# A change to a kernel

A Trainium2 kernel in Tile for eight cores. Each change is traced through the code before it is run; then its result is given, and at the end why.

## The inputs

From the reference program:

~~~python
D_MODEL = 2048
BATCH = 1
SEQ = 512
DEPTH = 1
CHUNK = 64
Q_BLOCK = 128
D_MIX = D_MODEL
HGRN_WIDTH = D_MIX // 2
HGRN_DK = 128
HGRN_HEADS = HGRN_WIDTH // HGRN_DK
HGRN_DV = HGRN_WIDTH // HGRN_HEADS
FOX_WIDTH = D_MIX - HGRN_WIDTH
FOX_HEAD_DIM = 128
FOX_HEADS = FOX_WIDTH // FOX_HEAD_DIM
D_FF = ((8 * D_MODEL // 3 + 255) // 256) * 256
CONV_WIDTH = 3
EPS = 1e-6
FOX_GATE_BIAS_OFFSET = 2.0
IN_SIZES = (HGRN_HEADS * HGRN_DK, HGRN_HEADS * HGRN_DK, HGRN_WIDTH, HGRN_WIDTH,
            FOX_WIDTH, FOX_WIDTH, FOX_WIDTH, FOX_HEADS)
D_IN = sum(IN_SIZES)
kernel_name = "hymba_hgrn2_fox_convffn_block"
_drawn_inputs = setup_float32
def setup_float32(seed: int = 0) -> dict:
    key = jax.random.key(0)
    ks = jax.random.split(key, 16)
    nrm = lambda k, shape, s: jax.random.normal(k, shape, jnp.float32) * s
    return {
        'x': nrm(ks[0], (BATCH, SEQ, D_MODEL), 1.0),
        'norm1_gain': 1.0 + nrm(ks[1], (DEPTH, D_MODEL), 0.02),
        'w_in': nrm(ks[2], (DEPTH, D_MODEL, D_IN), D_MODEL ** -0.5),
        'hgrn_lb_param': nrm(ks[3], (DEPTH + 1, HGRN_HEADS * HGRN_DK), 0.5),
        'hgrn_norm_gain': 1.0 + nrm(ks[4], (DEPTH, HGRN_DV), 0.02),
        'fox_gate_bias': FOX_GATE_BIAS_OFFSET + nrm(ks[5], (DEPTH, FOX_HEADS), 0.1),
        'w_out': nrm(ks[6], (DEPTH, D_MIX, D_MODEL), D_MIX ** -0.5),
        'norm2_gain': 1.0 + nrm(ks[7], (DEPTH, D_MODEL), 0.02),
        'w_ffn_gate': nrm(ks[8], (DEPTH, D_MODEL, D_FF), D_MODEL ** -0.5),
        'w_ffn_up': nrm(ks[9], (DEPTH, D_MODEL, D_FF), D_MODEL ** -0.5),
        'ffn_conv_w': nrm(ks[10], (DEPTH, CONV_WIDTH, D_FF), CONV_WIDTH ** -0.5),
        'ffn_conv_b': nrm(ks[11], (DEPTH, D_FF), 0.02),
        'w_ffn_down': nrm(ks[12], (DEPTH, D_FF, D_MODEL), D_FF ** -0.5),
        'final_norm_gain': 1.0 + nrm(ks[13], (D_MODEL,), 0.02),
    }
def setup_float32(seed=0):
    import zlib
    import numpy as np
    out = dict(_drawn_inputs(seed))
    spreads = {}
    factors = {'norm1_gain': 2.73,
     'hgrn_norm_gain': 6.597,
     'fox_gate_bias': 3.868,
     'norm2_gain': 4.107,
     'ffn_conv_b': 6.111,
     'final_norm_gain': 2.776}
    for name, (base, spread) in spreads.items():
        noise = np.random.default_rng([zlib.crc32(name.encode()), seed]).standard_normal(out[name].shape)
        drawn = base * np.exp(spread * noise) if base else spread * noise
        out[name] = __import__('jax').numpy.asarray(drawn.astype(out[name].dtype))
    for name, factor in factors.items():
        out[name] = (out[name] * factor).astype(out[name].dtype)
    return out
def setup_inputs():
    return {k: jnp.asarray(v).astype(jnp.bfloat16) for k, v in setup_float32(0).items()}
~~~

## The kernel

This version passes the check below. Parts that the changes do not touch are left out, as marked.

~~~python
from concourse import mybir
import concourse.bass as bass
BF = mybir.dt.bfloat16
F32 = mybir.dt.float32
Alu = mybir.AluOpType
Act = mybir.ActivationFunctionType
AX = mybir.AxisListType
GROUPS = [list(range(8))]
EPS = 1e-6
BIG = float(2 ** 60)
def input_shard_spec():
    S = ("core_a", "core_b", "hbm")
    return {
        "hgrn_lb_param": (None, S),
        "fox_gate_bias": (None, S),
        "w_out": (None, None, S),
        "norm2_gain": (None, S),
        "w_ffn_gate": (None, None, S),
        "w_ffn_up": (None, None, S),
        "ffn_conv_w": (None, None, S),
        "ffn_conv_b": (None, S),
        "w_ffn_down": (None, None, S),
        "final_norm_gain": (S,),
    }
def kernel(tc, ins, outs):
    nc = tc.nc
    pe, dve, act, pool, sp = nc.tensor, nc.vector, nc.scalar, nc.gpsimd, nc.sync
    out = outs[0]
    pid = nc.sync.partition_id()
    blk, par = pid // 2, pid % 2
# ... lines 31 to 33 left out
    with main_stack:
        cst = main_stack.enter_context(tc.sbuf_pool(name="cst", bufs=1))
        wp = main_stack.enter_context(tc.sbuf_pool(name="wp", bufs=1))
        sc = main_stack.enter_context(tc.sbuf_pool(name="sc", bufs=1))
        ps_stack = ExitStack()
        psE = ps_stack.enter_context(tc.psum_pool(name="psE", bufs=1))
        early = early_stack.enter_context(tc.sbuf_pool(name="early", bufs=1))
        PSB = {"pj": 3, "hgA": 1, "hgB": 1, "po": 1, "ps": 1, "pv": 1}
        def bank(tag, name):
            return psE.tile([128, 512], F32, name=name, tag=tag, bufs=PSB[tag])
        def bankh(tag, name):
            return psE.tile([128, 1024], BF, name=name, tag=tag, bufs=PSB[tag])
        def big(name):
            return psA.tile([128, 512], F32, name=name, tag="big", bufs=5)
        def small(name):
            return psA.tile([128, 512], F32, name=name, tag="small", bufs=3)
        ident = cst.tile([128, 128], BF, name="ident")
        identf = cst.tile([128, 128], F32, name="identf")
        onesf = cst.tile([128, 128], F32, name="onesf")
        onesb = cst.tile([128, 128], BF, name="onesb")
        nto = cst.tile([128, 256], BF, name="nto")
        negm = cst.tile([128, 128], BF, name="negm")
        hmask = cst.tile([128, 128], BF, name="hmask")
        rmask = cst.tile([128, 512], F32, name="rmask")
        epst = cst.tile([128, 1], F32, name="epst")
# ... lines 59 to 76 left out
        prm1 = cst.tile([8, 128], BF, name="prm1")
        prm2 = cst.tile([8, 128], BF, name="prm2")
        convr = cst.tile([4, 704], BF, name="convr")
        fbias = cst.tile([128, 1], BF, name="fbias")
        fgain = cst.tile([128, 256], BF, name="fgain")
        act.preload_act_table_set("natural_log_exp_and_others")
        def load_params():
            sp.dma_start(out=prm1[:],
                         in_=ins["norm1_gain"][0, bass.ds(par * 1024, 1024)].rearrange("(k p) -> k p", p=128))
            act.dma_start(out=prm2[2:4, :], in_=ins["hgrn_lb_param"][:, :])
            act.dma_start(out=prm2[4:5, :], in_=ins["hgrn_norm_gain"][:, :])
            act.dma_start(out=prm2[0:2, :], in_=ins["norm2_gain"][0].rearrange("(k p) -> k p", p=128))
            with nc.allow_non_contiguous_dma("scalar broadcast"):
                act.dma_start(out=fbias[:], in_=ins["fox_gate_bias"][0].partition_broadcast(128))
        x = ins["x"][0]
        w_in = ins["w_in"][0]
        xs = early.tile([128, 2048], BF, name="xs")
        hsend = [early.tile([128, 512], BF, name="hsend%d" % q) for q in range(2)]
        hT = [early.tile([128, 8, 512], BF, name="hT%d" % q) for q in range(2)]
        recv1 = [early.tile([128, 8, 512], BF, name="recv1_%d" % h) for h in range(2)]
        recv2 = [wp.tile([128, 8, 516], BF, name="recv2_%d" % h) for h in range(2)]
        OFF = {"qa": 0, "f": 1024, "ia": 2048, "g": 3072, "qb": 4096, "kb": 5120, "vb": 6144, "fb": 7168}
        wt = {c: early.tile([128, 16, 128], BF, name="w_" + c) for c in ("f", "qa", "kb", "qb", "g")}
        wia = early.tile([128, 16, 129], BF, name="wia")
        wvb = early.tile([128, 16, 128], BF, name="wvb")
        w_out_sb = early.tile([128, 16, 256], BF, name="w_out_sb")
        xo = early.tile([128, 4, 256], BF, name="xo")
        def load_w(dst, c, n=128):
            idx = bass.ds(pid + OFF[c], 1) if n == 1 else bass.ds(pid * 128 + OFF[c], 128)
            return sp.dma_start(out=dst, in_=w_in[:, idx].rearrange("(k p) f -> p k f", p=128))
        def load_wq(dst, c, ko, q):
            k0 = 8 * ko + 4 * q
            return sp.dma_start(out=dst[:, k0:k0 + 4, :], in_=w_in[128 * k0:128 * k0 + 512, bass.ds(
                pid * 128 + OFF[c], 128)].rearrange("(k p) f -> p k f", p=128))
        for q in range(2):
            sp.dma_start(out=xs[:, 1024 * q:1024 * q + 1024],
                         in_=x[bass.ds(blk * 128, 128), bass.ds(par * 1024 if q == 0 else 1024 - par * 1024, 1024)])
        load_params()
        load_w(wt["f"][:], "f")
        for ko in range(2):
            load_wq(wt["qa"], "qa", ko, 0)
        with nc.allow_non_contiguous_dma("gate column"):
            load_w(wia[:, :, 128:129], "fb", 1)
        def load_attn(after):
            loads = [load_wq(wt["qa"], "qa", ko, 1) for ko in range(2)] + [load_w(wia[:, :, 0:128], "ia")]
            loads.append(sp.dma_start(out=convr[0:3, :], in_=ins["ffn_conv_w"][0]))
            loads.append(sp.dma_start(out=convr[3:4, :], in_=ins["ffn_conv_b"][:, :]))
            loads.append(load_w(wt["kb"][:], "kb"))
            loads.append(load_w(wt["qb"][:], "qb"))
            loads.append(load_w(wt["g"][:], "g"))
            loads.append(load_w(wvb[:], "vb"))
            for q in range(2):
                loads.append(sp.dma_start(
                    out=w_out_sb[:, 8 * q:8 * q + 8, :],
                    in_=ins["w_out"][0, 1024 * q:1024 * q + 1024].rearrange("(k p) f -> p k f", p=128)))
            loads.append(sp.dma_start(out=xo[:], in_=x[:, bass.ds(pid * 256, 256)].rearrange("(b p) f -> p b f", p=128)))
            loads.append(sp.dma_start(out=wgu[:, :, 0:64], in_=g_in[:, :, 640:704]))
            loads.append(sp.dma_start(out=wgu[:, :, 64:128], in_=u_in[:, :, 640:704]))
            for k0 in (0, 8):
                loads.append(sp.dma_start(out=wg[:, k0:k0 + 8, 0:256], in_=g_in[:, k0:k0 + 8, 0:256]))
                loads.append(sp.dma_start(out=wu[:, k0:k0 + 8, 0:256], in_=u_in[:, k0:k0 + 8, 0:256]))
            pace(loads, after)
        def load_mid(after):
            loads = [sp.dma_start(out=wg[:, 0:8, 256:640], in_=g_in[:, 0:8, 256:640]),
                     sp.dma_start(out=wu[:, 0:8, 256:640], in_=u_in[:, 0:8, 256:640])]
            pace(loads, after)
        def pace(loads, after):
            dep = mybir.DependencyInfo(mybir.DependencyClass.Sync, mybir.DependencyReason.DATA)
            for ld in loads:
                tc.add_manual_dep(ld.ins, after.ins.name, dep, reason="keep the exchange ahead of the loads")
        wg = wp.tile([128, 16, 640], BF, name="wg")
        wu = wp.tile([128, 16, 640], BF, name="wu")
        wgu = wp.tile([128, 16, 128], BF, name="wgu")
        wdt = wp.tile([128, 4, 256], BF, name="wdt")
        g_in = ins["w_ffn_gate"][0].rearrange("(k p) f -> p k f", p=128)
        u_in = ins["w_ffn_up"][0].rearrange("(k p) f -> p k f", p=128)
        d_in = ins["w_ffn_down"][0]
        def load_rest(after):
            loads = []
            loads.append(sp.dma_start(out=wg[:, 8:16, 256:640], in_=g_in[:, 8:16, 256:640]))
            loads.append(sp.dma_start(out=wu[:, 8:16, 256:640], in_=u_in[:, 8:16, 256:640]))
            for par in range(2):
                loads.append(sp.dma_start(out=wdt[64 * par:64 * par + 64, :, :],
                                          in_=d_in.rearrange("(a two q) f -> two q a f", two=2, q=704)[par, 640:704]))
            loads.append(sp.dma_start(out=fgain[:], in_=ins["final_norm_gain"][:].partition_broadcast(128)))
            pace(loads, after)
        def load_wd(r):
            return sp.dma_start(out=wd[:, r], in_=d_in[r * 704:r * 704 + 640, :].rearrange("(j p) f -> p j f", p=128))
        kT = cst.tile([128, 512], BF, name="kT")
        vtm = cst.tile([128, 4, 256], BF, name="vtm")
        negc = cst.tile([128, 512], F32, name="negc")
        zf = cst.tile([128, 4], F32, name="zf")
        x1T = cst.tile([128, 2, 512], BF, name="x1T")
        aT = cst.tile([128, 6, 514], BF, name="aT")
        rs2b = [cst.tile([128, 256], F32, name="rs2b%d" % h) for h in range(2)]
        send1 = [cst.tile([128, 512], BF, name="send1_%d" % h) for h in range(2)]
        send2 = [cst.tile([128, 516], BF, name="send2_%d" % h) for h in range(2)]
        send3 = [cst.tile([128, 6, 256], BF, name="send3_%d" % h) for h in range(2)]
        send4 = [cst.tile([128, 258 if b < 3 else 130], BF, name="send4_%d" % b) for b in range(5)]
        prmc = cst.tile([128, 24], F32, name="prmc")
        gain1 = prmc[:, 0:16]
        gain2 = prmc[:, 16:18]
        ngain = prmc[:, 20:21]
        fbf = cst.tile([128, 1], F32, name="fbf")
        lbt = cst.tile([128, 8], F32, name="lbt")
        lb2 = cst.tile([128, 2], F32, name="lb2")
        lb, oml = lb2[:, 0:1], lb2[:, 1:2]
        convc = cst.tile([128, 6, 4], F32, name="convc")
        def prep_gain1():
            pp = bankh("ps", "pp1")
            pe.transpose(pp[:, 0:8], prm1[:], ident[0:8, 0:8])
            dve.tensor_copy(prmc[:, 0:8], pp[:, 0:8])
# ... lines 189 to 203 left out
        def prep_conv():
            convp = small("convp")[:].bitcast(BF)
            for j in range(6):
                n = 128 if j < 5 else 64
                pe.transpose(convp[0:n, 4 * j:4 * j + 4], convr[:, 128 * j:128 * j + n], ident[0:4, 0:4])
            dve.tensor_copy(convc[:, 0:5, :], convp[:, 0:20].rearrange("p (j c) -> p j c", c=4))
            dve.tensor_copy(convc[0:64, 5, :], convp[0:64, 20:24])
        def rstd_cols(dst, src, n):
            lnv = sc.tile([128, 2], F32, name="lnv", tag="lnv", bufs=2)
            act.activation(lnv[:], src, Act.Ln, bias=epst[:], scale=1.0 / n)
            act.activation(dst, lnv[:], Act.Exp, scale=-0.5)
        def diag(cols):
            dgs = []
            for i in range(2):
                dg = sc.tile([128, 128], F32, name="dg", tag="dg", bufs=2)
                dve.tensor_scalar(out=dg[:], in0=identf[:], scalar1=cols[:, i:i + 1], scalar2=None, op0=Alu.mult)
                dgs.append(dg)
            return dgs
        LATE = ("ur", "t", "fe", "fs", "jk")
        def t32(tag, bufs=1):
            return (sc if tag in LATE else early).tile([128, 256], F32, name=tag, tag=tag, bufs=bufs)
        def t16(tag, bufs=1):
            return (sc if tag in LATE else early).tile([128, 256], BF, name=tag, tag=tag, bufs=bufs)
        SCALE = 128.0 ** -0.5
        flags = set()
        sides = []
        st = {}
        ctl = {"live": 0, "S": None}
        def step_sides():
            for g in list(sides):
                try:
                    next(g)
                except StopIteration:
                    sides.remove(g)
        def idle(n):
            for _ in range(n):
                yield
        def until(*names):
            while not all(n in flags for n in names):
                yield
        def softsig(e, z):
            act.activation(e[:], z, Act.Exp, scale=-1.0)
            yield
            dve.tensor_scalar(out=e[:], in0=e[:], scalar1=BIG, scalar2=1.0, op0=Alu.min, op1=Alu.add)
            yield
            act.activation(e[:], e[:], Act.Ln)
            act.activation(e[:], e[:], Act.Exp, scale=-1.0)
            yield
        def bank_pj(name, half=False):
            while ctl["live"] >= 3:
                step_sides()
            ctl["live"] += 1
            return bankh("pj", name) if half else bank("pj", name)
        def pre_norm():
            ss = sc.tile([128, 5], F32, name="ss", tag="ss")
            junk = w_out_sb[:].rearrange("p k f -> p (k f)")
            act.activation(junk[:, 0:1024], xs[:, 0:1024], Act.Square,
                           accum_out=ss[:, 0:1])
            dve.tensor_tensor_reduce(out=junk[:, 1024:1664],
                                     in0=xs[:, 1024:1664], in1=xs[:, 1024:1664], scale=1.0, scalar=0.0,
                                     op0=Alu.mult, op1=Alu.add, accum_out=ss[:, 1:2])
            act.activation(junk[:, 1664:2048], xs[:, 1664:2048], Act.Square, accum_out=ss[:, 2:3])
            dve.tensor_reduce(out=ss[:, 3:4], in_=ss[:, 0:3], axis=AX.X, op=Alu.add)
            act.activation(ss[:, 4:5], ss[:, 3:4], Act.Ln, bias=epst[:], scale=1.0 / 2048.0)
            rs = sc.tile([128, 1], F32, name="rs1", tag="rs1")
            act.activation(rs[:], ss[:, 4:5], Act.Exp, scale=-0.5)
            dg = sc.tile([128, 2, 128], BF, name="dgx", tag="dgx")
            dve.tensor_scalar(out=dg[:, 0, :], in0=identf[:], scalar1=rs[:], scalar2=None, op0=Alu.mult)
            dve.scalar_tensor_tensor(out=dg[:, 1, :], in0=identf[:], scalar=rs[:], in1=dg[:, 0, :],
                                     op0=Alu.mult, op1=Alu.subtract)
            for q in range(2):
                p = bank("pj", "xt")
                for e in range(2):
                    for kk in range(4):
                        k = 4 * q + kk
                        pe.matmul(p[:, 128 * kk:128 * kk + 128], lhsT=xs[:, 128 * k:128 * k + 128], rhs=dg[:, e, :],
                                  start=(kk == 0 and e == 0), stop=(e == 1), skip_group_check=True)
                last = dve.tensor_tensor(out=hsend[q][:].rearrange("p (k t) -> p k t", k=4),
                                         in0=p[:].rearrange("p (k t) -> p k t", k=4),
                                         in1=gain1[:, 4 * q:4 * q + 4].unsqueeze(2).to_broadcast([128, 4, 128]),
                                         op=Alu.mult)
                gather(hT[q], hsend[q], q)
            return last
        def keep_warm(n):
            p = bank("ps", "warm")
            for _ in range(n):
                pe.matmul(p[:], lhsT=ident[:], rhs=xs[:, 0:512], start=True, stop=True)
        def hTk(k, t0, t1):
            q, kk = (k % 8) // 4, k % 4
            v = hT[q][:].rearrange("p (b two) (k t) -> p two k b t", two=2, k=4)[:, k // 8, kk]
            if t1 - t0 == 128:
                return v[:, t0 // 128, :]
            return v[:, t0 // 128:t1 // 128, :]
        KORD = [0, 1, 2, 3, 8, 9, 10, 11, 4, 5, 6, 7, 12, 13, 14, 15]
        def mm_fm(p, c, t0, t1, k0, k1, done):
            n = t1 - t0
            for i in range(k0, k1):
                k = KORD[i]
                pe.matmul(p[:, 0:n], lhsT=wt[c][:, k, :], rhs=hTk(k, t0, t1), start=(i == 0), stop=(i == 15))
                if (i + 1) % (1024 // n) == 0:
                    if i == 15:
                        st[done] = p
                        flags.add(done)
                    step_sides()
        def proj_fm(c):
            mm_fm(bank_pj("p_" + c), c, 0, 512, 0, 16, c)
        def proj_g(h):
            mm_fm(bank_pj("p_g"), "g", 256 * h, 256 * h + 256, 0, 16, "g%d" % h)
        def proj_tm(c, h):
            n = 129 if c == "ia" else 128
            w = wia if c == "ia" else wvb
            for b in (2 * h, 2 * h + 1):
                spare = c == "ia" and b % 2 == 0
                p = bank("pv", "p_ia") if spare else bank_pj("p_" + c)
                for k in range(16):
                    pe.matmul(p[:, 0:n], lhsT=hTk(k, 128 * b, 128 * b + 128), rhs=w[:, k, :],
                              start=(k == 0), stop=(k == 15))
                    if k == 7:
                        step_sides()
                o = 0 if c == "ia" else 128
                act.copy(vtm[:, b, o:o + 128], p[:, 0:128])
                if c == "ia":
                    dve.tensor_scalar(out=zf[:, b:b + 1], in0=p[:, 128:129], scalar1=fbf[:], scalar2=None,
                                      op0=Alu.add)
                ctl["live"] -= 0 if spare else 1
                if b % 2:
                    flags.add("%s%d" % (c, h))
                step_sides()
        def chain_hg():
            yield from until("f")
            z = early.tile([128, 512], F32, name="z")
            yield from softsig(z, st["f"][:])
            ctl["live"] -= 1
            yield
            f = early.tile([128, 512], F32, name="f")
            dve.tensor_scalar(out=f[:], in0=z[:], scalar1=oml, scalar2=lb, op0=Alu.mult, op1=Alu.add)
            yield
            act.activation(z[:], f[:], Act.Ln)
            yield
            b = early.tile([128, 512], F32, name="b")
            dve.tensor_tensor_scan(out=b[:], data0=rmask[:], data1=z[:], initial=0.0, op0=Alu.mult, op1=Alu.add)
            dve.tensor_scalar(out=f[:], in0=f[:], scalar1=-1.0, scalar2=1.0, op0=Alu.mult, op1=Alu.add)
            yield from idle(2)
            eb = early.tile([128, 512], F32, name="eb")
            act.activation(z[:], b[:], Act.Exp, scale=-1.0)
            act.activation(eb[:], b[:], Act.Exp)
            yield
            yield
            kd = early.tile([128, 512], BF, name="kd")
            dve.tensor_tensor(out=kd[:], in0=f[:], in1=z[:], op=Alu.mult)
            yield from until("qa")
            qd = early.tile([128, 512], BF, name="qd")
            dve.scalar_tensor_tensor(out=qd[:], in0=st["qa"][:], scalar=SCALE, in1=eb[:], op0=Alu.mult, op1=Alu.mult)
            ctl["live"] -= 1
            yield
            ke = early.tile([128, 512], BF, name="ke")
            eb8 = eb[:].rearrange("p (n c) -> p n c", c=64)
            dve.tensor_tensor(out=ke[:].rearrange("p (n c) -> p n c", c=64),
                              in0=kd[:].rearrange("p (n c) -> p n c", c=64),
                              in1=eb8[:, :, 63:64].to_broadcast([128, 8, 64]), op=Alu.mult)
            yield from idle(7)
            for h in range(2):
                hgA = bank("hgA", "hgA")
                hgB = bank("hgB", "hgB")
                pkv = hgB[:].bitcast(BF)
                for i in range(2):
# ... lines 370 to 397 left out
                for n in range(4):
                    S = ctl["S"]
# ... lines 400 to 403 left out
                    S2 = early.tile([128, 128], BF, name="S", tag="S", bufs=3)
                    u = pus[n % 2][:, 128 * (n // 2):128 * (n // 2) + 128]
                    if S is None:
                        dve.tensor_copy(S2[:], u)
                    else:
                        dve.scalar_tensor_tensor(out=S2[:], in0=S[:], scalar=eb[:, c0 + 63:c0 + 64], in1=u,
                                                 op0=Alu.mult, op1=Alu.add)
                    ctl["S"] = S2
                    yield from idle(1 + h)
                flags.add("S%d" % h)
                sides.append(chain_on(h, po))
        def chain_on(h, po):
            osq = t16("osq")
            act.activation(osq[:], po[:, 0:256], Act.Square)
            yield
            yield
            pe.matmul(po[:, 256:512], lhsT=onesb[:], rhs=osq[:], start=True, stop=True, skip_group_check=True)
            yield
            ro = t32("ro", 2)
            act.activation(ro[:], po[:, 256:512], Act.Ln, bias=epst[:], scale=1.0 / 128.0)
            act.activation(ro[:], ro[:], Act.Exp, scale=-0.5)
            yield
            dve.tensor_tensor(out=ro[:], in0=po[:, 0:256], in1=ro[:], op=Alu.mult)
            st["on%d" % h] = ro
            flags.add("hg%d" % h)
        def chain_fc(h):
            yield from until("ia%d" % h, *(["fc0"] if h else []))
            yield
            zz = zf[:, 2 * h:2 * h + 2]
            la = sc.tile([128, 2], F32, name="la", tag="la")
            lm = sc.tile([128, 2], F32, name="lm", tag="lm")
            dve.tensor_scalar(out=lm[:], in0=zz, scalar1=0.0, scalar2=None, op0=Alu.min)
            dve.scalar_tensor_tensor(out=la[:], in0=lm[:], scalar=2.0, in1=zz, op0=Alu.mult, op1=Alu.subtract)
            yield
            act.activation(la[:], la[:], Act.Exp)
            act.activation(la[:], la[:], Act.Ln, bias=1.0)
            yield
            lhi = sc.tile([128, 2], BF, name="lhi", tag="lhi")
            lhf = sc.tile([128, 2], F32, name="lhf", tag="lhf")
            dve.tensor_tensor(out=lm[:], in0=lm[:], in1=la[:], op=Alu.subtract)
            dve.tensor_copy(lhi[:], lm[:])
            dve.tensor_copy(lhf[:], lhi[:])
            dve.tensor_tensor(out=lm[:], in0=lm[:], in1=lhf[:], op=Alu.subtract)
            yield
            lfb = early.tile([128, 2, 2, 128], BF, name="lfb", tag="lfb")
            for i in range(2):
                dve.tensor_scalar(out=lfb[:, i, 0, :], in0=onesb[:], scalar1=lhf[:, i:i + 1], scalar2=None, op0=Alu.mult)
                dve.tensor_scalar(out=lfb[:, i, 1, :], in0=onesb[:], scalar1=lm[:, i:i + 1], scalar2=None, op0=Alu.mult)
                yield
            yield from idle(3)
            pc = bank("ps", "pc")
            for q in range(2):
                pe.matmul(pc[:, 0:256], lhsT=lfb[:, 0, q, :], rhs=nto[:], start=(q == 0), stop=False,
                          skip_group_check=True)
            for q in range(2):
                pe.matmul(pc[:, 128:256], lhsT=lfb[:, 1, q, :], rhs=nto[:, 0:128], start=False, stop=(q == 1),
                          skip_group_check=True)
            if h == 0:
                dve.tensor_copy(negc[:, 0:256], pc[:, 0:256])
            else:
                dve.tensor_scalar(out=negc[:, 256:512], in0=pc[:, 0:256], scalar1=negc[:, 255:256], scalar2=None,
                                  op0=Alu.add)
            yield
            flags.add("fc%d" % h)
        def chain_fk():
            yield from until("kb")
            act.copy(kT[:], st["kb"][:])
            ctl["live"] -= 1
            flags.add("kT")
        def chain_fq():
            yield from until("qb")
            qT = early.tile([128, 512], BF, name="qT")
            act.activation(qT[:], st["qb"][:], Act.Copy, scale=SCALE)
            ctl["live"] -= 1
            st["qT"] = qT
            flags.add("qT")
        def chain_fx():
            cur = {}
            for t in range(5):
                if t < 4:
                    yield from until("qT", "kT", "fc%d" % (t // 2))
                    if t == 0:
                        yield
                    K = 128 * (t + 1)
# ... lines 488 to 493 left out
                if t < 4:
                    s = early.tile([128, 512], F32, name="s", tag="s", bufs=2)
                    mx = sc.tile([128, 4], F32, name="mx", tag="mx", bufs=4)
# ... lines 497 to 500 left out
                if t > 0:
                    _, mp = cur[t - 1]
                    P = xs[:, 512 * t - 512:512 * t - 512 + 128 * t]
# ... lines 504 to 510 left out
        def chain_pv(h):
# ... lines 512 to 516 left out
            for i in range(2):
# ... lines 518 to 523 left out
                if h:
                    yield
                    PT = early.tile([128, 512], BF, name="PT", tag="PT", bufs=2)
# ... lines 527 to 529 left out
            if h == 0:
                PT = early.tile([128, 512], BF, name="PT", tag="PT", bufs=2)
# ... lines 532 to 536 left out
            for i in range(2):
                bq = 2 * h + i
                for j in range(bq + 1):
                    pe.matmul(pvs[i][:, 256 + 128 * i:384 + 128 * i], lhsT=vtm[:, j, 128:256],
                              rhs=PTs[i][:, 128 * j:128 * j + 128], start=(j == 0), stop=(j == bq),
                              skip_group_check=True)
            yield
            if h:
                dve.tensor_copy(send1[h][:, 384:512], pvs[1][:, 384:512])
                act.copy(send1[h][:, 256:384], pvs[0][:, 256:384])
            else:
                act.copy(send1[h][:, 256:512], pvs[0][:, 256:512])
            flags.add("pv%d" % h)
        def chain_g(h):
            yield from until("g%d" % h)
            zg = st["g%d" % h]
            sgg = t32("sgg", 2)
            yield from softsig(sgg, zg[:, 0:256])
            dve.scalar_tensor_tensor(out=sgg[:], in0=zg[:, 0:256], scalar=ngain, in1=sgg[:], op0=Alu.mult, op1=Alu.mult)
            ctl["live"] -= 1
            yield from until("hg%d" % h)
            dve.tensor_tensor(out=send1[h][:, 0:256], in0=st["on%d" % h][:], in1=sgg[:], op=Alu.mult)
            yield from until("pv%d" % h)
            gather(recv1[h], send1[h], 2 + h)
        def carry(dst, src):
            return dve.tensor_scalar(out=dst.bitcast(mybir.dt.uint32), in0=src.bitcast(mybir.dt.uint32),
                                     scalar1=0xFFFFFF7F, scalar2=None, op0=Alu.bitwise_and)
        def stage_w(h, mid=None):
            sq = early.tile([128, 512], BF, name="sq", tag="PT", bufs=2)
# ... lines 566 to 585 left out
            def finish():
                pq = small("pss")
                for i in range(2):
                    for m in range(2):
                        pe.matmul(pq[:, i:i + 1], lhsT=sq[:, 256 * m + 128 * i:256 * m + 128 * i + 128],
                                  rhs=onesb[:, 0:1], start=(m == 0), stop=(m == 1), skip_group_check=True)
                last = carry(send2[h][:, 512:516], pq[:, 0:2])
                gather(recv2[h], send2[h], 4 + h)
                if h == 0:
                    load_mid(last)
                return last
            return finish
        def norm2_a(h):
            tot = sc.tile([128, 2], F32, name="tot", tag="tot", bufs=2)
            dve.tensor_reduce(out=tot[:], in_=recv2[h][:, :, 512:516].bitcast(F32).rearrange("p r i -> p i r"),
                              axis=AX.X, op=Alu.add)
            rc = sc.tile([128, 2], F32, name="rc", tag="rc", bufs=2)
            rstd_cols(rc[:], tot[:], 2048.0)
            return diag(rc)
        def norm2_b(h, dgs):
            p = small("bc")
            for i in range(2):
                pe.matmul(p[:, 128 * i:128 * i + 128], lhsT=onesf[:], rhs=dgs[i][:], start=True, stop=True)
            act.copy(rs2b[h][:], p[:, 0:256])
# ... lines 610 to 648 left out
        PIECES = [(5,), (0, 1), (2, 3), (4,)]
# ... lines 650 to 652 left out
        with tc.collective(replica_groups=GROUPS, shared_outs=[t[:] for t in hT + recv1 + recv2], sems=6) as cc:
            def gather(dst, src, i):
                n = cc.remote_dma_broadcast_einops(dst[:], src[:], remote_sem=cc.sems[i], repeat="R p f -> S p R f")
                cc.wait_inc(cc.sems[i], n, acquire=[dst[:]])
            prep_gain1()
            load_attn(pre_norm())
# ... lines 659 to 661 left out
            dve.memset(aT[:, :, 0:2], 0.0)
            pf, pqa = bank_pj("p_f"), bank_pj("p_qa")
            sides.append(chain_hg())
            mm_fm(pf, "f", 0, 512, 0, 8, "f")
            mm_fm(pqa, "qa", 0, 512, 0, 8, "qa")
            mm_fm(pf, "f", 0, 512, 8, 16, "f")
            mm_fm(pqa, "qa", 0, 512, 8, 16, "qa")
            sides.append(chain_fc(0))
            proj_tm("ia", 0)
            proj_tm("ia", 1)
            sides.append(chain_fc(1))
            sides.append(chain_fk())
            proj_fm("kb")
            sides.append(chain_fq())
            sides.append(chain_fx())
            proj_fm("qb")
            sides.append(chain_pv(0))
            sides.append(chain_pv(1))
            for h in range(2):
                sides.append(chain_g(h))
                proj_g(h)
                proj_tm("vb", h)
            n = 0
            while sides:
                step_sides()
                n += 1
                assert n < 1000, flags
            ps_stack.close()
            psA = main_stack.enter_context(tc.psum_pool(name="psA", bufs=1, reuse_waits="tile"))
# ... lines 691 to 694 left out
            def hook():
                ctl["carry1"] = fin1()
                load_rest(ctl["carry1"])
                rcs[0] = norm2_a(0)
# ... lines 699 to 701 left out
        wd = late.tile([128, 8, 5, 256], BF, name="wd")
        pace([load_wd(r) for r in range(8)], ctl["carry1"])
        recv3 = [[late.tile([128, 8, 256 * len(pc)], BF, name="recv3_%d_%d" % (h, i)) for i, pc in enumerate(PIECES)]
                 for h in range(2)]
        recv4 = [late.tile([128, 8, 258 if b < 3 else 130], BF, name="recv4_%d" % b) for b in range(5)]
        tails = [late.tile([128, 4, 256], BF, name="tail%d" % h) for h in range(2)]
        with tc.collective(replica_groups=GROUPS,
                           shared_outs=[t[:] for t in recv3[0] + recv3[1] + recv4], sems=13) as cc:
            def ffn(h, after):
                for i, pc in enumerate(PIECES):
                    for j in pc:
# ... lines 713 to 722 left out
                    n = cc.remote_dma_broadcast_einops(dst, src, remote_sem=sem, repeat="R p f -> S p R f")
                    cc.wait_inc(sem, n, acquire=[dst])
            def tail_copy(h):
                v = recv3[h][0][0:64].rearrange("p (a two) t -> p two a t", two=2)
                for q in range(2):
                    dve.tensor_copy(tails[h][64 * q:64 * q + 64], v[:, q])
            def down(b):
                h, i = b // 2, b % 2
                p = big("pd")
                for m in range(2):
                    pe.matmul(p[:, 128 * m:128 * m + 128], lhsT=x1T[:, m, 128 * b:128 * b + 128], rhs=ident[:],
                              start=(m == 0), stop=False, skip_group_check=True)
                down_acc(p[:, 0:256], h, i, 0, 256)
                return p
            def down_acc(p, h, i, c0, c1):
                for a in range(4):
                    pe.matmul(p, lhsT=tails[h][:, a, 128 * i:128 * i + 128], rhs=wdt[:, a, c0:c1],
                              start=False, stop=False, skip_group_check=True)
                for q in (1, 2, 3):
                    for jj, j in enumerate(PIECES[q]):
                        for r in range(8):
                            pe.matmul(p, lhsT=recv3[h][q][:, r, 256 * jj + 128 * i:256 * jj + 128 * i + 128],
                                      rhs=wd[:, r, j, c0:c1], start=False, stop=(j == 4 and r == 7),
                                      skip_group_check=True)
            def send_out(b, dst, src):
                sem = cc.sems[8 + b]
                n = cc.remote_dma_broadcast_einops(dst[:], src[:], remote_sem=sem, repeat="R p f -> S p R f")
                cc.wait_inc(sem, n, acquire=[dst[:]])
            def final_a(b, p):
                jk = t16("jk")
                fss = sc.tile([128, 1], F32, name="fss", tag="fss", bufs=2)
                act.activation(jk[:], p[:, 0:256], Act.Square, accum_out=fss[:])
                dve.tensor_tensor(out=send4[b][:, 0:256], in0=p[:, 0:256], in1=fgain[:], op=Alu.mult)
                last = carry(send4[b][:, 256:258], fss[:])
                send_out(b, recv4[b], send4[b])
                return last
            def last_block():
                b = 3
                jk = t16("jk")
                for m in range(2):
# ... lines 763 to 767 left out
                    fss = sc.tile([128, 1], F32, name="fss", tag="fss", bufs=2)
# ... lines 769 to 775 left out
                fs = sc.tile([128, 4], F32, name="fs4", tag="fs4")
# ... lines 777 to 781 left out
                rs = sc.tile([128, 1], F32, name="frs", tag="frs", bufs=2)
                act.activation(rs[:], fs[:, 3:4], Act.Exp, scale=-0.5)
                o = late.tile([128, 2048], BF, name="o", tag="o", bufs=2)
                ov = o[:].rearrange("p (r f) -> p r f", r=8)
                def scaled(eng, m, r0, r1):
                    dst, src = ov[:, r0:r1, 128 * m:128 * m + 128], recv4[b + m][:, r0:r1, 0:128]
                    if eng is act:
                        act.activation(dst, src, Act.Copy, scale=rs[:])
                    else:
                        eng.tensor_scalar(out=dst, in0=src, scalar1=rs[:], scalar2=None, op0=Alu.mult)
# ... lines 792 to 798 left out
            def final_b(b):
                tot = sc.tile([128, 2], F32, name="ftot", tag="ftot", bufs=2)
# ... lines 801 to 803 left out
                rs = sc.tile([128, 1], F32, name="frs", tag="frs", bufs=2)
                act.activation(rs[:], tot[:, 1:2], Act.Exp, scale=-0.5)
                o = late.tile([128, 2048], BF, name="o", tag="o", bufs=2)
# ... lines 807 to 811 left out
            def n2a():
                rcs[1] = norm2_a(1)
# ... lines 814 to 824 left out
~~~

## The check

Each version is built for the chip and then run in the instruction-level simulator with its race detector on. The run must end, and the outputs must be finite and agree with the reference within bounds. A version can fail by a data race, a semaphore race, a deadlock, NaN or inf, wrong values, a read of memory that it has not written, or a refusal by the build. The simulator fills memory that was never written with NaN and refuses most reads of bytes that still belong to an earlier tile. Tile gives a tile its slot at its first write; tiles of one tag take their slots in the order in which the code first writes them, while other ready work may be reordered; a deadlock over slots is found when the kernel is built.

## Change 1, to the kernel above

~~~diff
--- before.py
+++ after.py
@@ -91,8 +91,8 @@
         x = ins["x"][0]
         w_in = ins["w_in"][0]
         xs = early.tile([128, 2048], BF, name="xs")
-        hsend = [early.tile([128, 512], BF, name="hsend%d" % q) for q in range(2)]
-        hT = [early.tile([128, 8, 512], BF, name="hT%d" % q) for q in range(2)]
+        hsend = [early.tile([128, 512 + 2 * q], BF, name="hsend%d" % q) for q in range(2)]
+        hT = [early.tile([128, 8, 512 + 2 * q], BF, name="hT%d" % q) for q in range(2)]
         recv1 = [early.tile([128, 8, 512], BF, name="recv1_%d" % h) for h in range(2)]
         recv2 = [wp.tile([128, 8, 516], BF, name="recv2_%d" % h) for h in range(2)]
         OFF = {"qa": 0, "f": 1024, "ia": 2048, "g": 3072, "qb": 4096, "kb": 5120, "vb": 6144, "fb": 7168}
@@ -104,21 +104,24 @@
         def load_w(dst, c, n=128):
             idx = bass.ds(pid + OFF[c], 1) if n == 1 else bass.ds(pid * 128 + OFF[c], 128)
             return sp.dma_start(out=dst, in_=w_in[:, idx].rearrange("(k p) f -> p k f", p=128))
-        def load_wq(dst, c, ko, q):
-            k0 = 8 * ko + 4 * q
-            return sp.dma_start(out=dst[:, k0:k0 + 4, :], in_=w_in[128 * k0:128 * k0 + 512, bass.ds(
+        def load_wk(dst, c, k0, n):
+            return sp.dma_start(out=dst[:, k0:k0 + n, 0:128], in_=w_in[128 * k0:128 * (k0 + n), bass.ds(
                 pid * 128 + OFF[c], 128)].rearrange("(k p) f -> p k f", p=128))
         for q in range(2):
-            sp.dma_start(out=xs[:, 1024 * q:1024 * q + 1024],
-                         in_=x[bass.ds(blk * 128, 128), bass.ds(par * 1024 if q == 0 else 1024 - par * 1024, 1024)])
+            sp.dma_start(out=xs[:, 512 * q:512 * q + 512],
+                         in_=x[bass.ds(blk * 128, 128), bass.ds(par * 1024 + 512 * q, 512)])
         load_params()
-        load_w(wt["f"][:], "f")
-        for ko in range(2):
-            load_wq(wt["qa"], "qa", ko, 0)
-        with nc.allow_non_contiguous_dma("gate column"):
-            load_w(wia[:, :, 128:129], "fb", 1)
+        for c in ("f", "qa"):
+            for k in (0, 8):
+                load_wk(wt[c], c, k, 4)
+        def load_f2(after):
+            pace([load_wk(wt["f"], "f", k, 4) for k in (4, 12)], after)
         def load_attn(after):
-            loads = [load_wq(wt["qa"], "qa", ko, 1) for ko in range(2)] + [load_w(wia[:, :, 0:128], "ia")]
+            loads = [load_wk(wt["qa"], "qa", k, 4) for k in (4, 12)]
+            loads.append(load_wk(wia, "ia", 0, 8))
+            with nc.allow_non_contiguous_dma("gate column"):
+                loads.append(load_w(wia[:, :, 128:129], "fb", 1))
+            loads.append(load_wk(wia, "ia", 8, 8))
             loads.append(sp.dma_start(out=convr[0:3, :], in_=ins["ffn_conv_w"][0]))
             loads.append(sp.dma_start(out=convr[3:4, :], in_=ins["ffn_conv_b"][:, :]))
             loads.append(load_w(wt["kb"][:], "kb"))
@@ -162,6 +165,8 @@
             pace(loads, after)
         def load_wd(r):
             return sp.dma_start(out=wd[:, r], in_=d_in[r * 704:r * 704 + 640, :].rearrange("(j p) f -> p j f", p=128))
+        rsb = early.tile([128, 512], F32, name="rsb")
+        rcol = cst.tile([128, 4], F32, name="rcol")
         kT = cst.tile([128, 512], BF, name="kT")
         vtm = cst.tile([128, 4, 256], BF, name="vtm")
         negc = cst.tile([128, 512], F32, name="negc")
@@ -255,42 +260,55 @@
             ctl["live"] += 1
             return bankh("pj", name) if half else bank("pj", name)
         def pre_norm():
-            ss = sc.tile([128, 5], F32, name="ss", tag="ss")
+            ss = sc.tile([128, 4], F32, name="ss", tag="ss")
             junk = w_out_sb[:].rearrange("p k f -> p (k f)")
-            act.activation(junk[:, 0:1024], xs[:, 0:1024], Act.Square,
-                           accum_out=ss[:, 0:1])
-            dve.tensor_tensor_reduce(out=junk[:, 1024:1664],
-                                     in0=xs[:, 1024:1664], in1=xs[:, 1024:1664], scale=1.0, scalar=0.0,
-                                     op0=Alu.mult, op1=Alu.add, accum_out=ss[:, 1:2])
-            act.activation(junk[:, 1664:2048], xs[:, 1664:2048], Act.Square, accum_out=ss[:, 2:3])
-            dve.tensor_reduce(out=ss[:, 3:4], in_=ss[:, 0:3], axis=AX.X, op=Alu.add)
-            act.activation(ss[:, 4:5], ss[:, 3:4], Act.Ln, bias=epst[:], scale=1.0 / 2048.0)
-            rs = sc.tile([128, 1], F32, name="rs1", tag="rs1")
-            act.activation(rs[:], ss[:, 4:5], Act.Exp, scale=-0.5)
-            dg = sc.tile([128, 2, 128], BF, name="dgx", tag="dgx")
-            dve.tensor_scalar(out=dg[:, 0, :], in0=identf[:], scalar1=rs[:], scalar2=None, op0=Alu.mult)
-            dve.scalar_tensor_tensor(out=dg[:, 1, :], in0=identf[:], scalar=rs[:], in1=dg[:, 0, :],
-                                     op0=Alu.mult, op1=Alu.subtract)
             for q in range(2):
-                p = bank("pj", "xt")
-                for e in range(2):
-                    for kk in range(4):
-                        k = 4 * q + kk
-                        pe.matmul(p[:, 128 * kk:128 * kk + 128], lhsT=xs[:, 128 * k:128 * k + 128], rhs=dg[:, e, :],
-                                  start=(kk == 0 and e == 0), stop=(e == 1), skip_group_check=True)
-                last = dve.tensor_tensor(out=hsend[q][:].rearrange("p (k t) -> p k t", k=4),
-                                         in0=p[:].rearrange("p (k t) -> p k t", k=4),
-                                         in1=gain1[:, 4 * q:4 * q + 4].unsqueeze(2).to_broadcast([128, 4, 128]),
-                                         op=Alu.mult)
-                gather(hT[q], hsend[q], q)
+                c = slice(512 * q, 512 * q + 512)
+                act.activation(junk[:, c], xs[:, c], Act.Square, accum_out=ss[:, q:q + 1])
+            for q in range(2):
+                p = bankh("pj", "xt")
+                for kk in range(4):
+                    o = 512 * q + 128 * kk
+                    pe.transpose(p[:, 128 * kk:128 * kk + 128], xs[:, o:o + 128], ident[:])
+                first = dve.tensor_tensor(out=hsend[q][:, 0:512].rearrange("p (k t) -> p k t", k=4),
+                                          in0=p[:, 0:512].rearrange("p (k t) -> p k t", k=4),
+                                          in1=gain1[:, 4 * q:4 * q + 4].unsqueeze(2).to_broadcast([128, 4, 128]),
+                                          op=Alu.mult)
+                if q == 0:
+                    gather(hT[0], hsend[0], 0)
+                    load_f2(first)
+            dve.tensor_tensor(out=ss[:, 2:3], in0=ss[:, 0:1], in1=ss[:, 1:2], op=Alu.add)
+            last = carry(hsend[1][:, 512:514], ss[:, 2:3])
+            gather(hT[1], hsend[1], 1)
             return last
+        def token_rstd():
+            v = hT[1][:, :, 512:514].bitcast(F32).rearrange("p (b two) o -> p two b o", two=2)[:, :, :, 0]
+            sq = sc.tile([128, 12], F32, name="sqs", tag="sqs")
+            dve.tensor_tensor(out=sq[:, 0:4], in0=v[:, 0], in1=v[:, 1], op=Alu.add)
+            act.activation(sq[:, 4:8], sq[:, 0:4], Act.Ln, bias=epst[:], scale=1.0 / 2048.0)
+            act.activation(rcol[:], sq[:, 4:8], Act.Exp, scale=-0.5)
+            hi = sc.tile([128, 4], BF, name="rhi", tag="rhi")
+            dve.tensor_copy(hi[:], rcol[:])
+            dve.tensor_tensor(out=sq[:, 8:12], in0=rcol[:], in1=hi[:], op=Alu.subtract)
+            for e, r in ((0, hi), (1, sq[:, 8:12])):
+                rdg = early.tile([128, 512], BF, name="rdg", tag="PT", bufs=2)
+                st["rdg%d" % e] = rdg
+                dve.tensor_tensor(out=rdg[:].rearrange("p (b t) -> p b t", b=4),
+                                  in0=r[:, :].unsqueeze(2).to_broadcast([128, 4, 128]),
+                                  in1=ident[:].unsqueeze(1).to_broadcast([128, 4, 128]), op=Alu.mult)
+        def bcast_rstd():
+            p = bank("ps", "prs")
+            for e in range(2):
+                pe.matmul(p[:], lhsT=onesb[:], rhs=st["rdg%d" % e][:], start=(e == 0), stop=(e == 1))
+            act.copy(rsb[:], p[:])
+            return p
         def keep_warm(n):
             p = bank("ps", "warm")
             for _ in range(n):
                 pe.matmul(p[:], lhsT=ident[:], rhs=xs[:, 0:512], start=True, stop=True)
         def hTk(k, t0, t1):
             q, kk = (k % 8) // 4, k % 4
-            v = hT[q][:].rearrange("p (b two) (k t) -> p two k b t", two=2, k=4)[:, k // 8, kk]
+            v = hT[q][:, :, 0:512].rearrange("p (b two) (k t) -> p two k b t", two=2, k=4)[:, k // 8, kk]
             if t1 - t0 == 128:
                 return v[:, t0 // 128, :]
             return v[:, t0 // 128:t1 // 128, :]
@@ -309,31 +327,43 @@
             mm_fm(bank_pj("p_" + c), c, 0, 512, 0, 16, c)
         def proj_g(h):
             mm_fm(bank_pj("p_g"), "g", 256 * h, 256 * h + 256, 0, 16, "g%d" % h)
-        def proj_tm(c, h):
-            n = 129 if c == "ia" else 128
-            w = wia if c == "ia" else wvb
+        def proj_ia():
+            ctl["live"] += 1
+            ps = [bank("pv", "p_ia"), bank("pj", "p_ia2")]
+            for kh in range(2):
+                for b in range(4):
+                    p = ps[b // 2][:, 129 * (b % 2):129 * (b % 2) + 129]
+                    for k in range(8 * kh, 8 * kh + 8):
+                        pe.matmul(p, lhsT=hTk(k, 128 * b, 128 * b + 128), rhs=wia[:, k, :],
+                                  start=(k == 0 and b % 2 == 0), stop=(k == 15), skip_group_check=True)
+                    if kh:
+                        act.activation(vtm[:, b, 0:128], p[:, 0:128], Act.Copy, scale=rcol[:, b:b + 1])
+                        dve.tensor_scalar(out=zf[:, b:b + 1], in0=p[:, 128:129], scalar1=rcol[:, b:b + 1],
+                                          scalar2=fbf[:], op0=Alu.mult, op1=Alu.add)
+                        if b % 2:
+                            flags.add("ia%d" % (b // 2))
+                    step_sides()
+            ctl["live"] -= 1
+        def proj_vb(h):
             for b in (2 * h, 2 * h + 1):
-                spare = c == "ia" and b % 2 == 0
-                p = bank("pv", "p_ia") if spare else bank_pj("p_" + c)
+                p = bank_pj("p_vb")
                 for k in range(16):
-                    pe.matmul(p[:, 0:n], lhsT=hTk(k, 128 * b, 128 * b + 128), rhs=w[:, k, :],
+                    pe.matmul(p[:, 0:128], lhsT=hTk(k, 128 * b, 128 * b + 128), rhs=wvb[:, k, :],
                               start=(k == 0), stop=(k == 15))
                     if k == 7:
                         step_sides()
-                o = 0 if c == "ia" else 128
-                act.copy(vtm[:, b, o:o + 128], p[:, 0:128])
-                if c == "ia":
-                    dve.tensor_scalar(out=zf[:, b:b + 1], in0=p[:, 128:129], scalar1=fbf[:], scalar2=None,
-                                      op0=Alu.add)
-                ctl["live"] -= 0 if spare else 1
+                act.activation(vtm[:, b, 128:256], p[:, 0:128], Act.Copy, scale=rcol[:, b:b + 1])
+                ctl["live"] -= 1
                 if b % 2:
-                    flags.add("%s%d" % (c, h))
+                    flags.add("vb%d" % h)
                 step_sides()
         def chain_hg():
             yield from until("f")
             z = early.tile([128, 512], F32, name="z")
-            yield from softsig(z, st["f"][:])
+            dve.tensor_tensor(out=z[:], in0=st["f"][:], in1=rsb[:], op=Alu.mult)
             ctl["live"] -= 1
+            yield
+            yield from softsig(z, z[:])
             yield
             f = early.tile([128, 512], F32, name="f")
             dve.tensor_scalar(out=f[:], in0=z[:], scalar1=oml, scalar2=lb, op0=Alu.mult, op1=Alu.add)
@@ -351,9 +381,11 @@
             yield
             kd = early.tile([128, 512], BF, name="kd")
             dve.tensor_tensor(out=kd[:], in0=f[:], in1=z[:], op=Alu.mult)
+            st["z"] = z
+            pool.tensor_tensor(out=f[:], in0=eb[:], in1=rsb[:], op=Alu.mult)
             yield from until("qa")
             qd = early.tile([128, 512], BF, name="qd")
-            dve.scalar_tensor_tensor(out=qd[:], in0=st["qa"][:], scalar=SCALE, in1=eb[:], op0=Alu.mult, op1=Alu.mult)
+            dve.scalar_tensor_tensor(out=qd[:], in0=st["qa"][:], scalar=SCALE, in1=f[:], op0=Alu.mult, op1=Alu.mult)
             ctl["live"] -= 1
             yield
             ke = early.tile([128, 512], BF, name="ke")
@@ -413,7 +445,7 @@
                 flags.add("S%d" % h)
                 sides.append(chain_on(h, po))
         def chain_on(h, po):
-            osq = t16("osq")
+            osq = t16("keT", 2)
             act.activation(osq[:], po[:, 0:256], Act.Square)
             yield
             yield
@@ -467,13 +499,13 @@
             flags.add("fc%d" % h)
         def chain_fk():
             yield from until("kb")
-            act.copy(kT[:], st["kb"][:])
+            dve.tensor_tensor(out=kT[:], in0=st["kb"][:], in1=rsb[:], op=Alu.mult)
             ctl["live"] -= 1
             flags.add("kT")
         def chain_fq():
             yield from until("qb")
             qT = early.tile([128, 512], BF, name="qT")
-            act.activation(qT[:], st["qb"][:], Act.Copy, scale=SCALE)
+            dve.scalar_tensor_tensor(out=qT[:], in0=st["qb"][:], scalar=SCALE, in1=rsb[:], op0=Alu.mult, op1=Alu.mult)
             ctl["live"] -= 1
             st["qT"] = qT
             flags.add("qT")
@@ -549,11 +581,13 @@
             flags.add("pv%d" % h)
         def chain_g(h):
             yield from until("g%d" % h)
-            zg = st["g%d" % h]
+            zg = st["z"][:, 256 * h:256 * h + 256]
+            dve.tensor_tensor(out=zg, in0=st["g%d" % h][:, 0:256], in1=rsb[:, 256 * h:256 * h + 256], op=Alu.mult)
+            ctl["live"] -= 1
+            yield
             sgg = t32("sgg", 2)
-            yield from softsig(sgg, zg[:, 0:256])
-            dve.scalar_tensor_tensor(out=sgg[:], in0=zg[:, 0:256], scalar=ngain, in1=sgg[:], op0=Alu.mult, op1=Alu.mult)
-            ctl["live"] -= 1
+            yield from softsig(sgg, zg)
+            dve.scalar_tensor_tensor(out=sgg[:], in0=zg, scalar=ngain, in1=sgg[:], op0=Alu.mult, op1=Alu.mult)
             yield from until("hg%d" % h)
             dve.tensor_tensor(out=send1[h][:, 0:256], in0=st["on%d" % h][:], in1=sgg[:], op=Alu.mult)
             yield from until("pv%d" % h)
@@ -664,12 +698,13 @@
             sides.append(chain_hg())
             mm_fm(pf, "f", 0, 512, 0, 8, "f")
             mm_fm(pqa, "qa", 0, 512, 0, 8, "qa")
+            token_rstd()
             mm_fm(pf, "f", 0, 512, 8, 16, "f")
+            bcast_rstd()
             mm_fm(pqa, "qa", 0, 512, 8, 16, "qa")
             sides.append(chain_fc(0))
-            proj_tm("ia", 0)
-            proj_tm("ia", 1)
             sides.append(chain_fc(1))
+            proj_ia()
             sides.append(chain_fk())
             proj_fm("kb")
             sides.append(chain_fq())
@@ -680,7 +715,7 @@
             for h in range(2):
                 sides.append(chain_g(h))
                 proj_g(h)
-                proj_tm("vb", h)
+                proj_vb(h)
             n = 0
             while sides:
                 step_sides()
~~~

### Trace

1. Hunks in diff order.
 - `hsend[1]` becomes [128, 514] and `hT[1]` [128, 8, 514]; the index-0 pair keeps 512.
 - `load_wq` becomes `load_wk(dst, c, k0, n)`; `xs` is loaded only in columns 0:1024; `f` and `qa` are loaded in quarters, `load_f2` brings the rest of `f`, and the gate column moves into `load_attn`.
 - New tiles are `rsb` (early, [128, 512] F32) and `rcol` (cst, [128, 4] F32).
 - `pre_norm` sends unscaled transposes plus a partial square sum in columns 512:514.
 - `token_rstd` makes `rcol` and two `rdg` tiles (tag PT, 2 slots); `bcast_rstd` makes `rsb` through the `ps` bank.
 - `hTk` slices 0:512. `proj_tm` splits into `proj_ia` (one `pv` and one `pj` bank) and `proj_vb`.
 - `chain_hg`, `chain_fk`, `chain_fq` and `chain_g` multiply by `rsb`; `osq` moves to tag keT.
 - The main sequence inserts `token_rstd()` and `bcast_rstd()` and reorders the `chain_fc` appends.

2. Exchange shapes. The source [128, 514] and destination [128, 8, 514] fit `repeat="R p f -> S p R f"`. The row pitch is 514 × 2 = 1028 bytes and the offset 1024 bytes; both are multiples of 4, so the F32 view of 512:514 is one aligned word per rank. The writer of those two columns is `carry(hsend[1][:, 512:514], ss[:, 2:3])`, issued before `gather(hT[1], hsend[1], 1)`. Every byte that is sent has a writer.

3. Does the square sum cover a whole row? The core pair of one `blk` holds `par * 1024 + 512 * q` for q = 0, 1, so 1024 columns each. `ss[:, 2:3]` adds both pieces. `token_rstd` views the ranks as `(b two)` and adds `v[:, 0]` and `v[:, 1]`, which gives 2048 columns with scale 1/2048. Partition p of block b is token 128b + p, because the partitions of `xs` are tokens. `rcol[p, b]` is the right statistic, and diag(r) under a ones matrix gives r[t] in every partition. The split into `hi` and remainder keeps precision.

4. `xs` columns 1024:2048 now have no load. Printed reads are `xs[:, o:o + 128]` with o at most 896, the squares up to 1024, and `keep_warm` at 0:512. `P` in `chain_fx` is `xs[:, 512 * t - 512:...]`; its writing lines are left out. No printed line reads the unloaded half.

5. `proj_ia` in PSUM. Bank 0 takes b = 0 at columns 0:129 and b = 1 at 129:258. Only b = 0, k = 0 has `start`. The PSUM page of the Trainium skill states that such a start clears bits over the whole bank and that a later matmul without it overwrites where the bit is clear. So b = 1, k = 0 overwrites, and the second half kh = 1 accumulates on set bits in both. Columns are disjoint, and 258 words fit in 512. The sums hold.

6. Operand legality. `pool.tensor_tensor(out=f[:], in0=eb[:], in1=rsb[:])` has only SBUF operands, which GpSimd may use. The transposes write bf16 in runs of 128 at even offsets, so each pair is an aligned word. The VectorE multiplies by `rsb` take one PSUM input and one SBUF input. Legal throughout.

7. Who writes `rsb` before each reader? The only writer is `act.copy(rsb[:], p[:])` in `bcast_rstd`. The main sequence is:
 `sides.append(chain_hg())`, then `mm_fm(pf, ..., 0, 8)`, `mm_fm(pqa, ..., 0, 8)`, `token_rstd()`, `mm_fm(pf, "f", 0, 512, 8, 16, "f")`, and only then `bcast_rstd()`.
 The question is whether `chain_hg` reaches its read of `rsb` before that last call.

8. Running `mm_fm` by hand. With n = 512, `1024 // n` is 2, so the inner branch fires when i + 1 is even.
 - First pf call: i = 1, 3, 5, 7. At i = 1 `step_sides()` starts `chain_hg`, which yields inside `until("f")`. The flag is unset through i = 7 and through the first pqa call.
 - Second pf call: i = 9, 11, 13 step with the flag still unset. At i = 15 the code runs `st[done] = p` and `flags.add(done)` with done = "f", and then `step_sides()` in the same branch, before `mm_fm` returns.

9. That step resumes `chain_hg` inside `until("f")`. The loop test now finds "f" and ends without another yield. The generator goes straight on to `z = early.tile(...)` and `dve.tensor_tensor(out=z[:], in0=st["f"][:], in1=rsb[:], op=Alu.mult)`, and reaches its first `yield` only after `ctl["live"] -= 1`. The read of `rsb` is therefore traced before `bcast_rstd()` has been called.

10. Could a dependency hold that read back? Dependencies follow the tile's earlier accesses in the order in which the code makes them. At this point `rsb` has none, so the later `act.copy` becomes a write after a read, and the order is fixed the wrong way round. `rsb` has no initial memset and no other printed writer, and the left-out lines of `chain_hg` start after this point. A tile also takes its slot at its first write, so this read precedes even the slot. Before the change the same step read only `st["f"]`, which was complete at i = 15.

11. The other readers come later. `chain_fk`, `chain_fq` and `chain_g` are appended after `bcast_rstd()`, and the `pool` read in `chain_hg` is several yields on. `rcol` is written in `token_rstd` before `proj_ia`. `rdg` takes both PT slots and is last read by the `prs` matmuls, ahead of any `PT` in code order. `st["z"]` is set well before `chain_g` uses it. Only the first multiply in `chain_hg` is out of order.

12. Weighing. The early read of `rsb` depends on no schedule, because Python order alone decides it. Its bytes have never been written, so the expected report is a read of unwritten memory. NaN flowing through `z` or a refusal at build time would be other faces of the same fault, and are less likely to be the first label. The forecast is a failure by reading `rsb` before its only write.

Verdict before the run: it reads memory that it has not written, or goes out of bounds (chance of passing: 3 in 100).

### Result

The version read memory that it had not written, or went out of bounds.

~~~text
concourse.bass_interp.WorkerFailure: Worker process crashed during simulation: 1 (exit code 1), 2 (exit code 1), 3 (exit code 1), 4 (exit code 1), 5 (exit code 1), 6 (exit code 1), 7 (exit code 1), 8 (exit code 1)
Worker 1 raised RuntimeError: Attempt to read data for sbuf tensor rsb_174 (id: 42) accessed memory that's uninitialized
(The other workers' errors are in this exception's `raised`, and on stderr.)
~~~

## Trying a fix

Steps 7 to 9 of the trace found it: `rsb_174` in the message is `rsb`, read by the first multiply of `chain_hg` before `bcast_rstd()` is called. The chain waits only for "f"; it must also wait for the broadcast, whose position after `pf` can stay.

~~~diff
--- before.py
+++ after.py
@@ -302,4 +302,5 @@
                 pe.matmul(p[:], lhsT=onesb[:], rhs=st["rdg%d" % e][:], start=(e == 0), stop=(e == 1))
             act.copy(rsb[:], p[:])
+            flags.add("rsb")
             return p
         def keep_warm(n):
@@ -359,5 +360,5 @@
                 step_sides()
         def chain_hg():
-            yield from until("f")
+            yield from until("f", "rsb")
             z = early.tile([128, 512], F32, name="z")
             dve.tensor_tensor(out=z[:], in0=st["f"][:], in1=rsb[:], op=Alu.mult)
~~~

`chain_hg` now resumes at i = 9 of the second `pqa` call, after the copy into `rsb` is in the code, so the read depends on the write. The chain moves by one step and frees `pf` before `proj_fm("kb")` asks for a bank; `live` stays at 3 or below. Faults behind the first one remain possible in the shared `proj_ia` banks, the reused `z`, or the left-out lines, but the printed accesses look ordered. Chance of passing: 85 in 100.

The patched version passed the check.

The run confirms that waiting for the added flag closes the read: the patched version passed, though it was not run on a chip. The patch cures the fault. It keeps `bcast_rstd()` after the `pf` matmuls and gives up one side step of `chain_hg`, which now resumes at i = 9 of the second `pqa` call. The later readers of `rsb` need no mending. The forecast's doubt about left-out lines brought no failure.

## Why change 1 failed

Tile takes dependencies from the order in which the code makes accesses, so a read traced before the only write has no producer. Before the change the chain's first operation read only `st["f"]`, complete when its flag was set.

A chip would be harmed too: by the code's order nothing makes the multiply wait for the copy, so `z` would be scaled by whatever SBUF held.

The trace in hindsight. Steps 8 and 9 decided it, and both hold.

Step 4 left `P` to omitted lines of `chain_fx`; the patched version's pass settles that doubt for the simulator.

To carry over. When a change gives a generator-driven chain a new input, check that the input's writer is traced before the step in which the chain reads it. That step can be the `step_sides()` call that runs right after the flag it waits on is added.
